# A change to a kernel

A Trainium2 kernel in Tile for eight cores. Each change is traced through the code before it is run; then its result is given, and at the end why.

## The inputs

From the reference program:

~~~python
D_MODEL = 2048
BATCH = 1
SEQ = 256
DEPTH = 1
GRID_W = 64
CTX_LEN = 256
RWKV_HEADS = 16
RWKV_HEAD_DIM = 64
RWKV_WIDTH = RWKV_HEADS * RWKV_HEAD_DIM
DECAY_LORA = 96
ICL_LORA = 96
GATE_LORA = 64
RWKV_GN_EPS = 64e-5
GLA_HEADS = 4
GLA_KEY_DIM = 128
GLA_VAL_DIM = 256
GLA_QK_WIDTH = GLA_HEADS * GLA_KEY_DIM
GLA_V_WIDTH = GLA_HEADS * GLA_VAL_DIM
GLA_GATE_LORA = 16
GLA_TAU = 16.0
GLA_CHUNK = 64
GLA_NORM_EPS = 1e-5
D_FF_RAW = -(-8 * D_MODEL // 3)
D_FF = -(-D_FF_RAW // 256) * 256
NORM_EPS = 1e-6
RWKV_SPLITS = (RWKV_WIDTH, RWKV_WIDTH, RWKV_WIDTH, DECAY_LORA, DECAY_LORA, ICL_LORA, ICL_LORA, GATE_LORA)
GLA_SPLITS = (GLA_QK_WIDTH, GLA_QK_WIDTH, GLA_V_WIDTH, GLA_V_WIDTH, GLA_GATE_LORA, GLA_GATE_LORA)
RWKV_IN = sum(RWKV_SPLITS)
MIX_IN = RWKV_IN + sum(GLA_SPLITS)
N_IN = MIX_IN + 2 * D_MODEL
kernel_name = 'hybrid_rwkv7_gla_gated_dit_block'
~~~

The reference program's inputs, by name, type and shape, before any split over the cores:

~~~text
x: bfloat16 [1, 256, 2048]
c: bfloat16 [1, 2048]
ctx: bfloat16 [1, 256, 2048]
c_ctx: bfloat16 [2048]
ada_w: bfloat16 [1, 2048, 12288]
ada_b: bfloat16 [1, 12288]
norm_pre_mix: bfloat16 [1, 2048]
norm_post_mix: bfloat16 [1, 2048]
norm_pre_ffn: bfloat16 [1, 2048]
norm_post_ffn: bfloat16 [1, 2048]
w_in: bfloat16 [1, 2048, 10720]
shift_mu: bfloat16 [1, 3520]
rwkv_w0: bfloat16 [1, 2, 1024]
rwkv_w2: bfloat16 [1, 2, 96, 1024]
rwkv_a0: bfloat16 [1, 2, 1024]
rwkv_a2: bfloat16 [1, 2, 96, 1024]
rwkv_g2: bfloat16 [1, 64, 1024]
rwkv_k_k: bfloat16 [1, 1024]
rwkv_k_a: bfloat16 [1, 1024]
rwkv_r_k: bfloat16 [1, 16, 64]
rwkv_ln_g: bfloat16 [1, 1024]
rwkv_ln_b: bfloat16 [1, 1024]
w_rwkv_up: bfloat16 [1, 1024, 2048]
gla_alpha_up: bfloat16 [1, 2, 16, 512]
gla_alpha_b: bfloat16 [1, 2, 512]
gla_norm_g: bfloat16 [1, 1024]
w_gla_up: bfloat16 [1, 1024, 2048]
w_out: bfloat16 [1, 2048, 2048]
ffn_w_gate: bfloat16 [1, 2048, 5632]
ffn_w_up: bfloat16 [1, 2048, 5632]
ffn_w_down: bfloat16 [1, 5632, 2048]
~~~

## The kernel

This version passes the check below. Parts that the changes do not touch are left out, as marked.

~~~python
import ml_dtypes
import numpy as np
import concourse.bass as bass
from concourse import mybir
GROUPS = [list(range(8))]
AF = mybir.ActivationFunctionType
OP = mybir.AluOpType
BF = mybir.dt.bfloat16
F32 = mybir.dt.float32
EXP_HALF = float(np.exp(-0.5))
def input_shard_spec():
    e = ("core_a", "core_b", "hbm")
    h = ("core_a", "core_b")
    return {
        "rwkv_w0": (None, None, e), "rwkv_a0": (None, None, e),
        "rwkv_w2": (None, None, None, e), "rwkv_a2": (None, None, None, e),
        "rwkv_g2": (None, None, e),
        "rwkv_k_k": (None, e), "rwkv_k_a": (None, e), "rwkv_ln_g": (None, e), "rwkv_ln_b": (None, e),
        "rwkv_r_k": (None, e, None),
        "w_rwkv_up": (None, None, e), "w_gla_up": (None, None, e), "w_out": (None, e, None),
        "ffn_w_gate": (None, None, e), "ffn_w_up": (None, None, e), "ffn_w_down": (None, e, None),
        "gla_alpha_up": (None, None, None, h), "gla_alpha_b": (None, None, h), "gla_norm_g": (None, e),
# ... lines 23 to 39 left out
    ident = np.eye(128, dtype=np.float32)
    headind = np.stack([p < 64, p >= 64], 1).astype(np.float32)
    center = ident - (p[:, None] // 64 == p[None, :] // 64) / 64.0
# ... lines 43 to 57 left out
def kernel(tc, ins, outs):
    nc = tc.nc
    V, S, T, Q = nc.vector, nc.scalar, nc.tensor, nc.gpsimd
    ds = bass.ds
    ins = {k: v[:] for k, v in ins.items()}
# ... lines 63 to 72 left out
    with tc.sbuf_pool(name="wpool", bufs=1) as wp, tc.sbuf_pool(name="tmp", bufs=1) as tp, \
            tc.psum_pool(name="psum", bufs=1) as pp:
        spid = nc.sync.partition_id()
# ... lines 76 to 78 left out
        def sb(shape, dt, name):
            size = int(np.prod(shape[1:])) * (2 if dt == BF else 4)
            if size <= 256:
                return tp.tile(shape, dt, name=name)
            cls = 512
            while cls < size:
                cls *= 2
            for odd in (544, 1056):
                if odd - 32 < size <= odd:
                    cls = odd
            if size > 512 * 10 and cls - size > 2048:
                cls = size
            q = pool_free.setdefault(cls, [])
            now[0] += 1
            if q and (cls > 1056 or now[0] - q[0][1] > 6):
                tag = q.pop(0)[0]
            else:
                pool_n[cls] = pool_n.get(cls, 0) + 1
                tag = f"c{cls}_{pool_n[cls]}"
            t_ = tp.tile(shape, dt, name=name, tag=tag)
            tile_tag[id(t_)] = (cls, tag, t_)
            return t_
        def free(*tiles):
            for t_ in tiles:
                cls, tag, _ = tile_tag.pop(id(t_))
                pool_free[cls].append((tag, now[0]))
        def wt(shape, name):
            return wp.tile(shape, BF, name=name, tag="w", bufs=11)
        def acc(name):
            return pp.tile([128, 512], F32, name=name, tag="acc", bufs=2)
        def sm(name, dt=F32, n=512):
            return pp.tile([128, n], dt, name=name, tag="sm", bufs=6)
        alln = [0]
        def anyps(name):
            alln[0] += 1
            return acc(name) if alln[0] % 4 == 0 else sm(name)
        SYNC = mybir.DependencyInfo(mybir.DependencyClass.Sync, mybir.DependencyReason.DATA)
        def gate(ins_, after):
            if after is not None:
                tc.add_manual_dep(ins_.ins, after.ins.name, SYNC, reason="gate")
        load_gate = [None]
        def ld_(out, in_):
            r = nc.sync.dma_start(out=out, in_=in_)
            gate(r, load_gate[0])
            return r
        def mm(out, lhsT, rhs, start=True, stop=True):
            return T.matmul(out, lhsT, rhs, start=start, stop=stop)
        def tt(out, a, b, op, eng=None):
            (eng or V).tensor_tensor(out, a, b, op=op)
        def ts(out, a, s1, s2, o0, o1, eng=None):
            (eng or V).tensor_scalar(out, a, s1, s2, op0=o0, op1=o1)
        def ts1(out, a, s1, o0, eng=None):
            (eng or V).tensor_scalar(out, a, s1, None, op0=o0)
        def stt(out, a, s, b, o0, o1):
            V.scalar_tensor_tensor(out, a, s, b, op0=o0, op1=o1)
        def act(out, a, f, scale=1.0, bias=0.0, **kw):
            S.activation(out, a, f, bias=bias, scale=scale, **kw)
        def bc(ap, n):
            return ap.unsqueeze(2).broadcast_to([ap.shape[0], ap.shape[1], n])
        class Exchanges:
            def __init__(self, dsts, n):
                self.cm = tc.collective(replica_groups=GROUPS, shared_outs=dsts, sems=n)
                self.cc = self.cm.__enter__()
                self.n = 0
            def send(self, dst, src, **kw):
                rs = self.cc.sems[self.n]
                self.n += 1
                inc = self.cc.remote_dma_broadcast_einops(dst, src, remote_sem=rs, **kw)
                self.cc.wait_inc(rs, inc, acquire=[dst])
            def close(self):
                self.cm.__exit__(None, None, None)
# ... lines 150 to 155 left out
        cst = sb([128, cdata.shape[1]], BF, "cst")
# ... lines 157 to 162 left out
        ident = idt[:]
        def C(name, rows=slice(0, 128)):
            a, b = coff[name]
            return cst[rows, a:b]
        rows = {}
        nrow = {}
        def prm_rows(tile_, name, n, src, eng=None, cols=slice(0, 128)):
            key = id(tile_)
            a = nrow.get(key, 0)
            nrow[key] = a + n
            rows[name] = (tile_, a)
            if eng == "sp":
                ld_(tile_[a:a + n, cols], src)
            else:
                (eng or nc.gpsimd).dma_start(out=tile_[a:a + n, cols], in_=src)
# ... lines 178 to 193 left out
        L = sb([128, 8, 512], BF, "L")
        ex = Exchanges([m1[:], L[:]], 2)
# ... lines 196 to 232 left out
        prmC = sb([128, 64], F32, "prmC")
        def pc(name, j=0, n=1):
            tile_, a = rows[name]
            return (prmA if tile_ is prA else prmB if tile_ is prB else prmC)[:, a + j:a + j + n]
        def ada_cols(ws, name, lo, hi, ps=None):
            n = len(ws)
            for k in range(lo, hi):
                for s_, w in enumerate(ws):
                    for t in range(2):
                        o = (s_ * 2 + t) * 2
                        T.matmul(ps[:, o:o + 2], w[:, k, t * 128:(t + 1) * 128], cT[:, k, :],
                                 start=(k == 0 and o == 0), stop=(k == 15 and o == n * 4 - 2))
        ps = sm("adaps1")
# ... lines 246 to 276 left out
        def dcols(n):
            a = dn[0]
            dn[0] += n
            return dcol[:, a:a + n]
# ... lines 281 to 309 left out
        def sq_act(k, a, b, c):
            act(sqj[:, a:b], xt[k // 2][:, k % 2, a:b], AF.Square, accum_out=ssx[:, k, c:c + 1])
        def sq_dve(k, a, b, c):
            xh = xt[k // 2][:, k % 2, a:b]
            V.scalar_tensor_tensor(sqv[:, 0:b - a], xh, 1.0, xh, op0=OP.mult, op1=OP.mult, accum_out=ssx[:, k, c:c + 1])
        def rs_(k):
            ts(rsx[:, k:k + 1], ssx[:, k, 0:1], ssx[:, k, 1:2], 1.0 / 2048, OP.add, OP.mult)
            Q.tensor_scalar(rsx[:, k:k + 1], rsx[:, k:k + 1], 1e-6, None, op0=OP.add)
            tt(rsx[:, k:k + 1], rsx[:, k:k + 1], mhalf[:, 0:1], OP.pow, Q)
        def scale_(k):
            ts1(xt[k // 2][:, k % 2, :], xt[k // 2][:, k % 2, :], rsx[:, k:k + 1], OP.mult)
        hTs = [wt([128, 8, 512], "hTa"), wt([128, 8, 512], "hTb")]
        def hTk(k, a, b):
            return hTs[k // 8][:, k % 8, a:b]
        tps = {}
        def trans(j, kg):
            ps = sm(f"xtp{j}{kg}", BF, 1024)
            for kq in range(4):
                k = 4 * kg + kq
                for t in range(2):
                    T.transpose(ps[:, kq * 256 + t * 128:kq * 256 + (t + 1) * 128], xt[j][:, t, k * 128:(k + 1) * 128], ident)
            tps[j, kg] = ps
        def evac(j, k, eng):
            o, i_ = hTk(k, j * 256, (j + 1) * 256), tps[j, k // 4][:, (k % 4) * 256:(k % 4 + 1) * 256]
            if eng == "V":
                ts(o, i_, s1[:, j, k:k + 1], b1[:, j, k:k + 1], OP.mult, OP.add)
            else:
                act(o, i_, AF.Identity, scale=s1[:, j, k:k + 1], bias=b1[:, j, k:k + 1])
# ... lines 338 to 351 left out
        warm = sm("warm")
# ... lines 353 to 378 left out
        for kg, eng in ((0, "V"), (1, "S"), (2, "V"), (3, "V")):
# ... lines 380 to 384 left out
        def proj_k(ps, w, ks, lo=0, n=512):
            for k in ks:
                T.matmul(ps[:, 0:n], w[:, k, :], hTk(k, lo, lo + n), start=(k == 0), stop=(k == 15))
# ... lines 388 to 407 left out
        ld_(gl_t[96:100, 4:8], ins["gla_alpha_up"][0, 1].rearrange("(s p) n -> p s n", p=4))
        prm_rows(prC, "ln_g", 1, ins["rwkv_ln_g"], "sp")
        prm_rows(prC, "ln_b", 1, ins["rwkv_ln_b"], "sp")
        prm_rows(prC, "r_k", 1, ins["rwkv_r_k"].rearrange("a h p -> a (h p)"), "sp")
# ... lines 412 to 415 left out
        prm_rows(prC, "npostF", 16, ins["norm_post_ffn"].rearrange("a (k p) -> (a k) p", p=128), "sp")
        hsp = nc.sync.snap(spid // 2)
        wC = wt([128, 2, 16, 128], "wC")
        wD = wt([128, 2, 16, 128], "wD")
        ld_(wC[:, 0], win[:, :, ds(hsp * 128 + 4032, 128)])
        ld_(wD[:, 0], win[:, :, ds(hsp * 128 + 3520, 128)])
        ld_(wC[:, 1], win[:, :, ds(spid * 128 + 4544, 128)])
        ld_(wD[:, 1], win[:, :, ds(spid * 128 + 5568, 128)])
        wG = []
        for j in range(2):
            w = wt([128, 16, 256], f"wG{j}")
            ld_(w[:], win[:, :, ds(spid * 256 + 6624 + 2048 * j, 256)])
            wG.append(w)
        ada2 = []
        for sec in range(2, 6):
            w = wt([128, 16, 256], f"ada{sec}")
            ld_(w[:], ada_v[:, :, ds(spid * 256 + sec * 2048, 256)])
            ada2.append(w)
        pmask = sb([128, 8], F32, "pmask")
        ld_(pmask[:], ptab[ds(spid * 128, 128), :])
        csl = sb([16, 512], BF, "csl")
        ld_(csl[:], seltab[:])
        gind = sb([128, 128], F32, "gind")
        ld_(gind[:], gtab[:])
        xres = sb([128, 512], BF, "xres")
        for g in range(4):
            for t in range(2):
                ld_(xres[32 * g + 16 * t:32 * g + 16 * t + 16, :], ins["x"][0, ds(spid * 16 + t * 128, 16), g * 512:(g + 1) * 512])
        wU = wt([128, 2, 8, 256], "wU")
        ld_(wU[:, 1], ins["w_gla_up"][0].rearrange("(k p) n -> p k n", p=128))
        ld_(wU[:, 0], ins["w_rwkv_up"][0].rearrange("(k p) n -> p k n", p=128))
        wO = wt([128, 2, 2048], "wO")
        ld_(wO[:], ins["w_out"][0].rearrange("(k p) n -> p k n", p=128))
        HP = (slice(0, 64), slice(64, 128))
        def mask(d, j):
            a = coff["masks"][0] + (d * 8 + j) * 64
            return cst[:, a:a + 64]
        def mask_b(d, j, n):
            return mask(d, j).unsqueeze(1).broadcast_to([128, n, 64])
        def c64(ap):
            return ap.rearrange("p (c t) -> p c t", t=64)
        def permuted(ap):
            return ap.rearrange("p (c r) -> p r c", r=4)
        def nat(ap):
            return ap.rearrange("p (r c) -> p r c", r=4)
        def col_rsqrt(ps_ap, n, name, mul, add, maxv=None):
            c_ = sb([128, n], F32, name + "c")
            if maxv is None:
                ts(c_[:], ps_ap, mul, add, OP.mult, OP.add)
            else:
                ts1(c_[:], ps_ap, maxv, OP.max)
            o = sb([128, n], F32, name + "r")
            tt(o[:], c_[:], mhalf[:, 0:n], OP.pow, Q)
            return o
        def shift_a(ps, name, col, segs):
            S.copy(pads[name][:, :, 1:257], ps[:, 0:segs * 256].rearrange("p (s t) -> p s t", t=256))
        def shift_b(cen, name, col, segs):
            pd = pads[name]
            sm_ = sb([128, segs, 256], BF, name + "sum")
            cen = sb([128, segs, 256], BF, name + "cen")
            tt(sm_[:], pd[:, :, 0:256], pd[:, :, 2:258], OP.add)
            ts1(cen[:], pd[:, :, 1:257], omu[:, col:col + 1], OP.mult)
            ts1(sm_[:], sm_[:], hmu[:, col:col + 1], OP.mult)
            out = sb([128, segs * 256], BF, name + "mix")
            tt(out[:].rearrange("p (s t) -> p s t", t=256), sm_[:], cen[:], OP.add)
            free(pd, cen, sm_)
            return out
        def tok64_mm(src, name):
            ps = sm(name + "ps")
            for c in range(8):
                for h in HP:
                    mm(ps[h, c * 64:(c + 1) * 64], src[h, c * 64:(c + 1) * 64], ident[h, h])
            return ps
        def tok64(src, name):
            ps = tok64_mm(src, name)
            o = sb([128, 512], BF, name)
            S.copy(o[:], ps[:])
            return o
        def blockmm(out, lhs, rhs, chunks, start=True, stop=True, oo=0, ro=0):
            for c in chunks:
                for h in HP:
                    mm(out[h, (c - oo) * 64:(c - oo + 1) * 64], lhs[h, c * 64:(c + 1) * 64],
                       rhs[h, (c - ro) * 64:(c - ro + 1) * 64], start=start, stop=stop)
# ... lines 499 to 512 left out
        ps = sm("kss")
# ... lines 514 to 519 left out
        def tw_(d):
            tw = sb([48, 2, 512], BF, f"d{d}tw")
            act(tw[:], L[0:48, 2 * d:2 * d + 2, :], AF.Tanh)
            dirs[d]["tw"] = tw
        def zw(d):
            ps = sm(f"d{d}zw")
            for s_ in range(2):
                mm(ps[:], w2t[:, d, s_, :], dirs[d]["tw"][:, s_, :], start=(s_ == 0), stop=(s_ == 1))
            ld = sb([128, 512], F32, f"d{d}ld")
            act(ld[:], ps[:], AF.Tanh, scale=0.5, bias=hw0[:, d:d + 1])
            dirs[d]["ld"] = ld
            free(dirs[d]["tw"])
        def za(d):
            ps = sm(f"d{d}za")
            for s_ in range(2):
                mm(ps[:], a2t[:, d, s_, :], L[0:48, 4 + 2 * d + s_, :], start=(s_ == 0), stop=(s_ == 1))
            tha = sb([128, 512], BF, f"d{d}tha")
            act(tha[:], ps[:], AF.Tanh, scale=0.5, bias=ha0[:, d:d + 1])
            an = sb([128, 512], BF, f"d{d}an")
            ts(an[:], tha[:], -0.5, -0.5, OP.mult, OP.add, Q)
            dirs[d].update(tha=tha, an=an)
        def be0_(d):
            be0 = sb([128, 512], BF, f"d{d}be0")
            tt(be0[:], kk[:], dirs[d]["an"][:], OP.mult)
            dirs[d]["be0"] = be0
            free(dirs[d]["an"])
        def scan_(d):
            ld = dirs[d]["ld"]
            ts(ld[:], ld[:], -0.5 * EXP_HALF, -0.5 * EXP_HALF, OP.mult, OP.add)
            b = sb([128, 512], F32, f"d{d}b")
            if d == 0:
                V.tensor_tensor_scan(b[:], reset[:], ld[:], 0.0, op0=OP.mult, op1=OP.add)
            else:
                V.tensor_tensor_scan(b[:, ::-1], reset[:], ld[:, ::-1], 0.0, op0=OP.mult, op1=OP.add)
            dirs[d]["b"] = b
        def exps(d):
            D = dirs[d]
# ... lines 557 to 565 left out
        def kd_(d):
            D = dirs[d]
            fk = sb([128, 512], BF, f"d{d}fk")
            ts(fk[:], D["tha"][:], hka, oka, OP.mult, OP.add)
            kd = sb([128, 512], BF, f"d{d}kd")
            tt(kd[:], km[:], fk[:], OP.mult)
            D.update(kd=kd)
            free(D["tha"], fk)
        def albe(d):
            D = dirs[d]
            al = sb([128, 512], BF, f"d{d}al")
            tt(c64(al[:]), c64(kk[:]), D["Wprev"], OP.mult)
            be = sb([128, 512], BF, f"d{d}be")
            tt(be[:], D["be0"][:], D["Em"][:], OP.mult)
            D.update(al=al, be=be)
            free(D["be0"])
        def ka_(d):
            D = dirs[d]
            ka = sb([128, 512], BF, f"d{d}ka")
            tt(ka[:], D["kd"][:], D["Em"][:], OP.mult)
            D.update(ka=ka)
            free(D["Em"])
        def rho_(d):
            D = dirs[d]
            rho = sb([128, 256], BF, f"d{d}rho")
            tt(c64(rho[:]), c64(rm[:]), D["Win"], OP.mult)
            D.update(rho=rho)
            free(Eps[d])
        def NT_mm(d):
            D = dirs[d]
            D["NTp"] = sm(f"e{d}NT")
            blockmm(D["NTp"], D["be"], D["al"], A8)
        def NT_ev(d):
            D = dirs[d]
            NT = sb([128, 512], BF, f"e{d}NTs")
            tt(c64(NT[:]), c64(D["NTp"][:]), mask_b(d, 0, 8), OP.mult)
            tt(c64(NT[:]), c64(NT[:]), C("ident2").unsqueeze(1).broadcast_to([128, 8, 64]), OP.add)
            TbT = sb([128, 512], BF, f"e{d}TbT0")
            tt(c64(TbT[:]), c64(NT[:]), mask_b(d, 2, 8), OP.mult)
            D.update(NT=NT, TbT=TbT)
        def Tb0(d):
            D = dirs[d]
            D["Tb"] = tok64(D["TbT"], f"e{d}Tb")
        def LK_(d):
            D = dirs[d]
            ps = sm(f"e{d}LK")
            blockmm(ps, D["ka"], D["al"], A8)
            LK = sb([128, 512], BF, f"e{d}LKs")
            tt(c64(LK[:]), c64(ps[:]), mask_b(d, 0, 8), OP.mult)
            D["LK"] = LK
        def M_(d):
            D = dirs[d]
            ps = sm(f"e{d}M")
            blockmm(ps, D["ka"], D["rho"], X4, oo=4, ro=4)
            for c in X4:
                for h in HP:
                    mm(ps[h, 256 + (c - 4) * 64:256 + (c - 3) * 64], D["be"][h, c * 64:(c + 1) * 64], D["rho"][h, (c - 4) * 64:(c - 3) * 64])
            M = sb([128, 512], BF, f"e{d}Ms")
            tt(c64(M[:]), c64(ps[:]), mask_b(d, 1, 8), OP.mult)
            D["M"] = M
        def tk(d, a, b):
            D = dirs[d]
            if a == "al":
                D["AZ"] = sb([128, 8, 2, 64], BF, f"e{d}AZ")
                ps = tok64_mm(D[a], f"e{d}{b}")
                S.copy(D["AZ"][:, :, 0, :], c64(ps[:]))
            else:
                D[b] = tok64(D[a], f"e{d}{b}")
            if a != "be":
                free(D[a])
        def Z_(d):
            D = dirs[d]
            ps = sm(f"e{d}Z")
            blockmm(ps, D["LK"], vtok, A8)
            S.copy(D["AZ"][:, :, 1, :], c64(ps[:]))
            free(D["LK"])
        def lev_W(d, l):
            D = dirs[d]
            ps = sm(f"i{d}{l}W")
            blockmm(ps, D["NT"], D["Tb"], A8)
            W = sb([128, 512], BF, f"i{d}{l}Ws")
            tt(c64(W[:]), c64(ps[:]), mask_b(d, 3 + l, 8), OP.mult)
            D["W"] = W
        def lev_T(d, l):
            D = dirs[d]
            W, Tb, TbT = D["W"], D["Tb"], D["TbT"]
            if l < 4:
                ps = sm(f"i{d}{l}T")
                blockmm(ps, TbT, W, A8)
                nb = sb([128, 512], BF, f"i{d}{l}nb")
                S.copy(nb[:], ps[:])
            ps = sm(f"i{d}{l}TT")
            blockmm(ps, W, TbT, A8)
            nT = sb([128, 512], BF, f"i{d}{l}nT")
            S.copy(nT[:], ps[:])
            free(W, TbT)
            if l < 4:
                free(Tb)
                D["Tb"] = nb
            D["TbT"] = nT
        def f_AU(d, hf):
            D = dirs[d]
            if hf == 0:
                D["AU"] = sb([128, 8, 2, 64], BF, f"f{d}AU")
            ps = sm(f"f{d}AU{hf}")
            for c in range(4 * hf, 4 * hf + 4):
                o = (c - 4 * hf) * 128
                for h in HP:
                    mm(ps[h, o:o + 128], D["TbT"][h, c * 64:(c + 1) * 64], D["AZ"][h, c].rearrange("p a b -> p (a b)"))
            (S.copy if hf == 0 else V.tensor_copy)(D["AU"][:, 4 * hf:4 * hf + 4].rearrange("p a b c -> p (a b c)"), ps[:])
        identrow = sb([128, 512], BF, "identrow")
        Q.tensor_copy(c64(identrow[:]), C("ident2").unsqueeze(1).broadcast_to([128, 8, 64]))
        def f_P(d):
            D = dirs[d]
# ... lines 680 to 684 left out
            PT = sb([128, 512], BF, f"f{d}PTs")
            S.copy(PT[:], ps[:])
            D["PT"] = PT
        def f_R(d):
            D = dirs[d]
# ... lines 690 to 698 left out
        G = dict()
        gdir = [dict(), dict()]
        def g_z(d):
            ps = sm(f"gz{d}")
            for s_ in range(4):
                mm(ps[:], gl_t[96:100, 4 * d + s_, :], L[96:100, 4 * d + s_, :], start=(s_ == 0), stop=(s_ == 3))
            gdir[d]["z"] = ps
        def g_sp():
            for d in range(2):
                ps = gdir[d]["z"]
                sp = sb([128, 512], F32, f"gsp{d}")
                act(sp[:, 0:256], ps[:, 0:256], AF.Softplus, scale=-1.0, bias=nab[:, d:d + 1])
                act(permuted(sp[:, 256:512]), nat(ps[:, 256:512]), AF.Softplus, scale=-1.0, bias=nab[:, d:d + 1])
                gdir[d]["sp"] = sp
        def g_scan(d):
            sp = gdir[d]["sp"]
            cx = sb([128, 257], F32, f"g{d}cx")
            cb = sb([128, 256], F32, f"g{d}cb")
            if d == 0:
                Q.memset(cx[:, 256:257], 0.0)
                V.tensor_tensor_scan(cx[:, 0:256][:, ::-1], onesb[:], sp[:, 0:256][:, ::-1], 0.0, op0=OP.mult, op1=OP.add)
                V.tensor_tensor_scan(cb[:], reset[:, 0:256], sp[:, 256:512], 0.0, op0=OP.mult, op1=OP.add)
            else:
                Q.memset(cx[:, 0:1], 0.0)
                V.tensor_tensor_scan(cx[:, 1:257], onesb[:], sp[:, 0:256], 0.0, op0=OP.mult, op1=OP.add)
                V.tensor_tensor_scan(cb[:, ::-1], reset[:, 0:256], sp[:, 256:512][:, ::-1], 0.0, op0=OP.mult, op1=OP.add)
            gdir[d].update(cx=cx, cb=cb)
        def g_rb(d):
            cb = gdir[d]["cb"]
            mid = 31 if d == 0 else 32
            rb = sb([128, 256], F32, f"g{d}rb")
            tt(c64(rb[:]), c64(cb[:]), c64(cb[:])[:, :, mid:mid + 1].broadcast_to([128, 4, 64]), OP.subtract, Q)
            gdir[d]["rb"] = rb
        def g_exp(d):
            E_ = gdir[d]
            cx, cb, rb = E_["cx"], E_["cb"], E_["rb"]
            mid, end = (31, 63) if d == 0 else (32, 0)
            cxe = cx[:, 1:257] if d == 0 else cx[:, 0:256]
            exx = sb([128, 256], BF, f"g{d}ex")
            act(exx[:], cxe, AF.Exp, scale=-1.0 / 16)
            eq = sb([128, 256], BF, f"g{d}eq")
            ek = sb([128, 256], BF, f"g{d}ek")
            act(eq[:], rb[:], AF.Exp, scale=-1.0 / 16)
            act(ek[:], rb[:], AF.Exp, scale=1.0 / 16)
            m_ = c64(cb[:])[:, :, mid]
            e_ = c64(rb[:])[:, :, end]
            fac = sb([128, 4], F32, f"g{d}fac")
            f0 = sb([128, 4], F32, f"g{d}f0")
            act(f0[:], m_, AF.Exp, scale=-1.0 / 16)
            Q.memset(fac[:], 0.0)
            if d == 0:
                tt(fac[:, 0:3], e_[:, 0:3], m_[:, 1:4], OP.add, Q)
            else:
                tt(fac[:, 1:4], e_[:, 1:4], m_[:, 0:3], OP.add, Q)
            act(fac[:], fac[:], AF.Exp, scale=-1.0 / 16)
            E_.update(exx=exx, eq=eq, ek=ek, fac=fac, f0=f0)
            free(E_["sp"], cx, cb, rb)
        def g_kx(d):
            E_ = gdir[d]
            kx = sb([128, 512], BF, f"g{d}kx")
            tt(kx[:, 0:256], G["gk"][:, 0:256], E_["exx"][:], OP.mult, Q)
            tt(kx[:, 256:512], G["gk"][:, 256:512], E_["ek"][:], OP.mult, Q)
            E_["kx"] = kx
            free(E_["exx"], E_["ek"])
        def g_qx(d):
            E_ = gdir[d]
            qx = sb([128, 256], BF, f"g{d}qx")
            tt(qx[:], G["gq"][:], E_["eq"][:], OP.mult, Q)
            E_["qx"] = qx
            free(E_["eq"])
        def g_kt(d):
            E_ = gdir[d]
            ps = sm(f"g{d}kt")
            for t in range(4):
                mm(ps[:, t * 128:(t + 1) * 128], E_["kx"][:, t * 128:(t + 1) * 128], ident)
            kt = sb([128, 4, 128], BF, f"g{d}kts")
            S.copy(kt[:], ps[:].rearrange("p (t v) -> p t v", v=128))
            E_["kt"] = kt
        def g_k(a, b):
            if a == 0:
                G["psk"] = acc("p_gk")
            proj_k(G["psk"], wC[:, 0], range(a, b))
            if b == 16:
                gk = sb([128, 512], BF, "gk")
                S.copy(gk[:, 0:256], G["psk"][:, 0:256])
                S.copy(permuted(gk[:, 256:512]), nat(G["psk"][:, 256:512]))
                G["gk"] = gk
        def g_v(a, b):
            if a == 0:
                G["psv"] = acc("p_gv")
            proj_k(G["psv"], wC[:, 1], range(a, b))
            if b == 16:
                gvm = sb([128, 512], BF, "gvm")
                S.copy(gvm[:, 0:256], G["psv"][:, 0:256])
                S.copy(permuted(gvm[:, 256:512]), nat(G["psv"][:, 256:512]))
                G["gvm"] = gvm
# ... lines 795 to 805 left out
        def g_q(a, b):
            if a == 0:
                G["psq"] = acc("p_gq")
            proj_k(G["psq"], wD[:, 0], range(a, b), 256, 256)
            if b == 16:
                gq = sb([128, 256], BF, "gq")
                act(permuted(gq[:]), nat(G["psq"][:, 0:256]), AF.Copy, scale=float(128 ** -0.5))
                G["gq"] = gq
# ... lines 814 to 835 left out
        def g_zero():
            G["att"] = sb([128, 2, 2, 2, 64], BF, "att")
            Q.memset(G["att"][:], 0.0)
            G["gve"] = [sb([128, 2, 128], BF, "gve0"), sb([128, 2, 128], BF, "gve1")]
            for e in range(2):
                Q.memset(G["gve"][e][HP[1 - e]], 0.0)
        def g_out():
            ps = sm("g2ps")
            for s_ in range(8):
                mm(ps[:, 0:256], gl_t[64:72, s_, :], L[64:72, s_, 256:512], start=(s_ == 0), stop=(s_ == 7))
            G["out"] = gout = sb([128, 256], BF, "gout")
            S.copy(gout[:], ps[:, 0:256])
            free(L)
        cords = [[0, 1, 2, 3], [3, 2, 1, 0]]
        def g_S(d, i):
            D = gdir[d]
# ... lines 852 to 863 left out
            D[f"s{cord[i]}"] = s_
        def g_o():
            ops = sm("o_gla")
            for pr in range(2):
                o = ops[:, pr * 128:(pr + 1) * 128]
                for d in range(2):
                    mm(o, G["gvt"][:, 2 + pr, :], G["att"][:, d, pr].rearrange("p a b -> p (a b)"), d == 0, False)
                for e in range(2):
                    c = 2 * pr + e
                    for d in range(2):
                        mm(ops[:, c * 64:(c + 1) * 64], gdir[d][f"s{c}"][:], gdir[d]["qx"][:, c * 64:(c + 1) * 64], False, d == 1 and e == 1)
            gsq = sb([128, 256], BF, "gsq")
            act(gsq[:], ops[:, 0:256], AF.Square)
            og = sb([128, 256], F32, "og")
            stt(og[:], ops[:, 0:256], pc("ng"), G["gsil"][:], OP.mult, OP.mult)
            G.update(gsq=gsq, og=og)
        def g_ss():
            ps = sm("gss")
            for t in range(2):
                mm(ps[:, t:t + 1], G["gsq"][:, t * 128:(t + 1) * 128], onesb[:, 0:1])
            gss = sb([128, 2], F32, "gss_s")
            V.tensor_copy(gss[:], ps[:, 0:2])
            exB.send(gsa[:], gss[:], repeat="R p a -> S p R a")
        def g_rs():
            gsm = sb([128, 2, 8], F32, "gsm")
            tt(gsm[:], gsa[:].rearrange("p r a -> p a r"), pmask[:].unsqueeze(1).broadcast_to([128, 2, 8]), OP.mult)
            gst = sb([128, 2], F32, "gst")
            V.reduce_sum(gst[:], gsm[:], axis=mybir.AxisListType.X)
            G["grs"] = col_rsqrt(gst[:], 2, "grs", 1.0 / 256, 1e-5)
        yb_op = [None]
        def g_y():
            grb = sb([128, 2, 128], BF, "grb")
            ts1(grb[:], bc(G["grs"][:], 128), 0.5, OP.mult)
            ps = sm("grbp")
            for t in range(2):
                mm(ps[:, t * 128:(t + 1) * 128], grb[:, t, :], ident)
            yb = sb([128, 256], BF, "yb")
            yb_op[0] = V.tensor_tensor(nat(yb[:]), permuted(G["og"][:]), permuted(ps[:, 0:256]), op=OP.mult)
            exB.send(YB[:], yb[:], repeat="R p f -> S p R f")
        gth2 = [sb([128, 2, 256], BF, f"gate{j}") for j in range(2)]
        gps = {}
        def gate_mm(j, a, b):
            if a == 0:
                gps[j] = acc(f"p_gate{j}")
            for i in range(a, b):
                t, k = i // 16, i % 16
                T.matmul(gps[j][:, t * 256:(t + 1) * 256], wG[j][:, k, t * 128:(t + 1) * 128], hTk(k, 256, 512), start=(k == 0), stop=(k == 15))
            if b == 32:
                act(gth2[j][:], gps[j][:].rearrange("p (t f) -> p t f", t=2), AF.Tanh, scale=0.5)
        m2 = sb([128, 8, 8], F32, "m2")
        gsa = sb([128, 8, 2], F32, "gsa")
        YB = sb([128, 8, 256], BF, "YB")
        YA = sb([128, 8, 256], BF, "YA")
        fill = []
        def F(n=1):
            for _ in range(n):
                if fill:
                    fill.pop(0)()
        tw_(0)
        za(0)
# ... lines 924 to 928 left out
        ps = sm("knb")
        for t in range(4):
            mm(ps[:, t * 128:(t + 1) * 128], rnb[:, 2 * t:2 * t + 2, :].rearrange("p a b -> p (a b)"), ident)
        scan_(0)
        kk = sb([128, 512], BF, "kk")
        stt(kk[:], km[:], pc("k_k"), ps[:], OP.mult, OP.mult)
        free(sqk, rnb)
        zw(1)
# ... lines 937 to 946 left out
        shift_a(vps, "v", 2, 2)
        fill += [lambda i=i: g_k(i, i + 1) for i in range(16)]
        fill += [lambda i=i: g_q(i, i + 2) for i in range(0, 16, 2)]
        fill += [lambda i=i: g_v(i, i + 1) for i in range(16)]
        fill += [lambda i=i: g_g(i, i + 2) for i in range(0, 16, 2)]
        g_z(0)
        g_z(1)
# ... lines 954 to 958 left out
        albe(1)
        lev_W(0, 0)
        F(1)
        NT_mm(1)
        lev_T(0, 0)
        NT_ev(1)
        F(3)
        Tb0(1)
        g_scan(0)
        lev_W(0, 1)
        F(2)
        shift_a(rps, "r", 0, 1)
        kd_(0)
        lev_T(0, 1)
        lev_W(1, 0)
        g_scan(1)
        g_rb(0)
# ... lines 976 to 979 left out
        lev_T(1, 0)
        F(2)
        lev_W(1, 1)
        lev_T(0, 2)
        g_exp(0)
        g_exp(1)
        F(6)
        vm = shift_b(None, "v", 2, 2)
        lev_W(0, 3)
        lev_T(1, 1)
        F(2)
        tk(0, "al", "at")
        LK_(0)
# ... lines 993 to 1046 left out
        for D in dirs:
# ... lines 1048 to 1052 left out
        for i in range(8):
            for d in range(2):
                D = dirs[d]
                c = order[d][i]
                cs = slice(c * 64, (c + 1) * 64)
                D[f"S{i}"] = St[d]
                if i < 7:
# ... lines 1060 to 1066 left out
                    nS = sb([128, 64], BF, f"S{d}{i}")
                    ts1(nS[:], ps[:, cs], D["Wc"][:, c:c + 1], OP.mult)
                    St[d] = nS
                F(1)
        gates = [lambda j=j, i=i: gate_mm(j, i, i + 4) for j in range(2) for i in range(0, 32, 4)]
        yps = sm("yps")
        for x_ in range(4):
            c = x_ + 4
            cs = slice(c * 64, (c + 1) * 64)
            xs = slice(x_ * 64, (x_ + 1) * 64)
            for d in range(2):
                D = dirs[d]
                i = order[d].index(c)
                for h in HP:
                    mm(yps[h, xs], vtok[h, cs], D["M"][h, xs], d == 0, False)
                    mm(yps[h, xs], D["AU"][h, c, 1], D["M"][h, 256 + x_ * 64:256 + (x_ + 1) * 64], False, False)
                    mm(yps[h, xs], D[f"S{i}"][h, :], D["Rh"][h, xs], False, d == 1)
        g_o()
        fill += gates
        a2ps = sm("adaps2")
        fill += [lambda i=i: ada_cols(ada2, "2", i, i + 4, a2ps) for i in range(0, 16, 4)]
        ysb = sb([128, 256], BF, "ysb")
        V.tensor_copy(ysb[:], yps[:, 0:256])
        ksum = sb([128, 256], BF, "ksum2")
        tt(ksum[:], dirs[0]["kd"][:, 256:512], dirs[1]["kd"][:, 256:512], OP.add)
        F(1)
        ps = sm("ycp")
        mm(ps[:, 0:256], C("center"), ysb[:])
        g_ss()
        ysq = sb([128, 256], BF, "ysq")
        act(ysq[:], ps[:, 0:256], AF.Square)
        rk = sb([128, 256], BF, "rk")
        stt(rk[:], rm[:], pc("r_k"), ksum[:], OP.mult, OP.mult)
        ps2 = sm("bon")
        ps3 = sm("yvar")
        F(1)
        for t in range(2):
            mm(ps3[:, 2 * t:2 * t + 2], ysq[:, t * 128:(t + 1) * 128], C("headmean"))
        yr = col_rsqrt(ps3[:, 0:4], 4, "yr", 1.0, 64e-5)
        mm(ps2[:, 0:256], C("headones"), rk[:])
        F(2)
        yc = sb([128, 256], F32, "yc")
        ts1(yc[:], ps[:, 0:256], pc("ln_g"), OP.mult)
        bonus = sb([128, 256], BF, "bonus")
        tt(bonus[:], ps2[:, 0:256], vm[:, 256:512], OP.mult)
        ts1(bonus[:], bonus[:], pc("ln_b"), OP.add)
        yrb = sb([128, 4, 64], BF, "yrb")
        V.tensor_copy(yrb[:], bc(yr[:], 64))
        ps = sm("yrbp")
        for t in range(2):
            mm(ps[:, t * 128:(t + 1) * 128], yrb[:, 2 * t:2 * t + 2, :].rearrange("p a b -> p (a b)"), ident)
        F(2)
        tt(yc[:], yc[:], ps[:, 0:256], OP.mult)
        tt(yc[:], yc[:], bonus[:], OP.add)
        ya = sb([128, 256], BF, "ya")
        tt(ya[:], yc[:], G["out"][:], OP.mult)
        g_rs()
        exB.send(YA[:], ya[:], repeat="R p f -> S p R f")
# ... lines 1125 to 1127 left out
        mod2 = sb([128, 8], F32, "mod2")
        tt(mod2[:], a2ps[:, 0:16].rearrange("p (a b) -> p a b", b=2)[:, :, 0], pc("adab", 4, 8), OP.add)
        load_gate[0] = yb_op[0]
        exB.send(m2[:], mod2[:], repeat="R p a -> S p R a")
        exB.close()
        for D in gdir:
            free(D["kx"], D["qx"], D["kt"])
        free(ysb, ysq, yc, yrb, bonus, G["out"], ksum, rk, rm, vm, km, kk, vtok)
        free(*[G[n] for n in ("gk", "gq", "gvt", "att", "og", "gsq", "gsil")])
        for D in dirs:
# ... lines 1138 to 1140 left out
        wF = [[None] * 4, [None] * 4]
        def load_F(hf, q):
            w = wt([128, 4, 2, 352], f"wF{hf}{q}")
            ld_(w[:, :, 0, :], gv[:, 4 * q:4 * q + 4, hf * 352:hf * 352 + 352])
            ld_(w[:, :, 1, :], uv[:, 4 * q:4 * q + 4, hf * 352:hf * 352 + 352])
            wF[hf][q] = w
        wN = []
        dv = ins["ffn_w_down"][0]
        KD = [(0, 128), (128, 128), (256, 96), (352, 128), (480, 128), (608, 96)]
        def load_N(j):
            w = wt([128, 2, 2048], f"wN{j}")
            for i in range(2):
                a, n = KD[2 * j + i]
                ld_(w[0:n, i], dv[a:a + n])
            wN.append(w)
        for q in range(4):
            load_F(0, q)
        mT = sb([128, 2, 256], BF, "mT")
        mb = sb([128, 2, 256], F32, "mb")
        ma = sb([128, 2, 256], F32, "ma")
        for j, Y in ((0, YA), (1, YB)):
            ps = acc(f"p_up{j}")
            for t in range(2):
                for k in range(8):
                    T.matmul(ps[:, t * 256:(t + 1) * 256], wU[:, j, k, t * 128:(t + 1) * 128], Y[:, k, :], start=(k == 0), stop=(k == 7))
            pv = ps[:].rearrange("p (a b) -> p a b", b=256)
            if j == 0:
                stt(mb[:], gth2[j][:], 1.0, pv, OP.add, OP.mult)
            else:
                for t in range(2):
                    tk_ = slice(t * 128, t * 128 + 128)
                    stt(ma[:, :, tk_], gth2[j][:, :, tk_], 1.0, pv[:, :, tk_], OP.add, OP.mult)
                    tt(mT[:, :, tk_], ma[:, :, tk_], mb[:, :, tk_], OP.add)
        free(ma, mb, YA, YB, *gth2)
        def sec2(j):
            return m2[:, :, 2 * j:2 * j + 2]
        def k16(ap):
            return ap.rearrange("p (r t) -> p r t", t=2)
        gxc = sb([128, 128], BF, "gxc")
        sh2 = sb([128, 16], F32, "sh2")
        s2 = sb([128, 16], F32, "s2")
        RB = [sb([128, 512], BF, f"RB{j}") for j in range(4)]
        gr = sb([16, 512], BF, "gxr")
        csum = sb([128, 4], F32, "csum")
        xS = sb([128, 512], F32, "xS")
        junk = sb([128, 512], BF, "junk")
        def mod_cols():
            tt(k16(gxc[:, 0:16]), sec2(0), k16(pc("npost", 0, 16)), OP.mult)
            tt(k16(gxc[:, 16:32]), sec2(3), k16(pc("npostF", 0, 16)), OP.mult)
            ts1(k16(s2[:]), sec2(2), 1.0, OP.add)
            tt(gxc[:, 32:48], s2[:], pc("npreF", 0, 16), OP.mult)
            V.tensor_copy(k16(gxc[:, 48:64]), sec2(1))
            ptg = sm("gxt", BF, 1024)
            for j in range(4):
                T.transpose(ptg[0:16, 128 * j:128 * j + 128], gxc[:, 16 * j:16 * j + 16], ident)
            V.tensor_copy(gr[:], ptg[0:16, 0:512])
        def mod_rows():
            act(junk[:], xres[:], AF.Square, accum_out=csum[:, 3:4])
            for j in (0, 2, 3, 1):
                ps = sm(f"gxb{j}")
                for c in range(4):
                    mm(ps[:, c * 128:(c + 1) * 128], csl[:, c * 128:(c + 1) * 128], gr[:, 128 * j:128 * j + 128])
                if j in (0, 3):
                    V.tensor_copy(RB[j][:], ps[:])
                else:
                    S.copy(RB[j][:], ps[:])
            tt(xS[:], xres[:], RB[2][:], OP.mult)
        zlast = [None]
        def token_reduce(name, kt, lhs, rhs, scale, ex, rcv, mid=None):
            part = sb([128, 4, 2, 512], BF, "part")
            zp = sm(name + "z")
            for fg in range(4):
                for t in range(2):
                    ps = acc(f"{name}{fg}{t}") if t == 0 else sm(f"{name}{fg}{t}")
                    for k in range(kt):
                        T.matmul(ps[:], lhs(k, t), rhs(k, fg), start=(k == 0), stop=(k == kt - 1))
                    if t == 0:
                        act(part[:, fg, t], ps[:], AF.Copy, scale=scale)
                    else:
                        ts1(part[:, fg, t], ps[:], scale, OP.mult)
                ex.send(rcv[:, fg], part[:, fg], rearrange="R (S q) t f -> S (R q) t f")
            if mid is not None:
                mid()
            for fg in range(4):
                for t in range(2):
                    zlast[0] = T.matmul(zp[32 * fg:32 * fg + 32, :], C("sel")[:, t * 32:(t + 1) * 32], rcv[:, fg, t],
                                        start=(t == 0), stop=(t == 1))
            free(part, rcv)
            return zp
        rcv = sb([128, 4, 2, 512], BF, "rcv")
        H2 = [sb([128, 8, 8, 32], BF, "H2a"), sb([128, 8, 8, 32], BF, "H2b")]
        mod_cols()
        ex = Exchanges([rcv[:], H2[0][:], H2[1][:]], 6)
        z = token_reduce("wo", 2, lambda k, t: mT[:, k, t * 128:(t + 1) * 128], lambda k, g: wO[:, k, g * 512:(g + 1) * 512], 0.5, ex, rcv, mod_rows)
        load_gate[0] = zlast[0]
        for q in range(3):
            load_F(1, q)
        u = sb([128, 512], F32, "u")
        uS = sb([128, 512], F32, "uS")
        jv = sb([128, 512], BF, "jv")
        tt(u[:], z[:], RB[0][:], OP.mult)
        act(junk[:], z[:], AF.Square, accum_out=csum[:, 0:1])
        act(junk[:], u[:], AF.Square, accum_out=csum[:, 1:2])
        V.scalar_tensor_tensor(jv[:], u[:], 2.0, xres[:], op0=OP.mult, op1=OP.mult, accum_out=csum[:, 2:3])
        ps = sm("rzsp")
        mm(ps[:, 0:4], gind[:], csum[:])
        rz = col_rsqrt(ps[:, 0:1], 1, "rz", 1.0 / 2048, 1e-6)
        sg = sb([128, 4], F32, "sg")
        ts1(sg[:], ps[:, 0:4], 1.0 / 2048, OP.mult)
        ts1(sg[:, 3:4], sg[:, 3:4], 1e-6, OP.add)
        tt(uS[:], u[:], RB[2][:], OP.mult)
        t1 = sb([128, 2], F32, "t1")
        ts(t1[:, 0:1], sg[:, 1:2], rz[:], sg[:, 2:3], OP.mult, OP.add)
        ts(t1[:, 1:2], t1[:, 0:1], rz[:], sg[:, 3:4], OP.mult, OP.add)
        ts1(t1[:, 1:2], t1[:, 1:2], 1e-6, OP.max)
        r2 = sb([128, 1], F32, "r2")
        tt(r2[:], t1[:, 1:2], mhalf[:, 0:1], OP.pow, Q)
        yS = sb([128, 512], F32, "yS")
        hn = sb([128, 512], BF, "hn")
        h2 = [sb([128, 8, 32], BF, "h2a"), sb([128, 8, 32], BF, "h2b")]
        hs = [slice(0, 256), slice(256, 512)]
        for hf in range(2):
            stt(yS[:, hs[hf]], uS[:, hs[hf]], rz[:], xS[:, hs[hf]], OP.mult, OP.add)
        for hf in range(2):
            stt(hn[:, hs[hf]], yS[:, hs[hf]], r2[:], RB[3][:, hs[hf]], OP.mult, OP.add)
            ps = sm(f"hnt{hf}", BF, 1024)
            for c in range(2):
                o = hf * 256 + c * 128
                T.transpose(ps[:, c * 128:(c + 1) * 128], hn[:, o:o + 128], ident)
            load_gate[0] = S.copy(h2[hf][:].rearrange("p (g c) i -> p g c i", c=2), ps[:, 0:256].rearrange("p (c g i) -> p g c i", c=2, g=4))
            ex.send(H2[hf][:], h2[hf][:], repeat="R p k i -> S p R k i")
        ex.close()
        x2 = sb([128, 512], F32, "x2")
        stt(x2[:], u[:], rz[:], xres[:], OP.mult, OP.add)
        rcv2 = sb([128, 4, 2, 512], BF, "rcv2")
        XO = [sb([128, 8, 256], BF, "XOa"), sb([128, 8, 256], BF, "XOb")]
        ex = Exchanges([rcv2[:], XO[0][:], XO[1][:]], 6)
        free(u, uS, xS, yS, hn, jv)
        load_F(1, 3)
        for j in range(3):
            load_N(j)
        load_gate[0] = None
        def rhs2(k):
            return H2[k % 4 // 2][:, :, (k // 4) * 2 + k % 2, :].rearrange("p r (t q) -> p t r q", t=2)
        korder = [k for k in range(16) if k % 4 < 2] + [k for k in range(16) if k % 4 >= 2]
        actT = sb([128, 6, 256], BF, "actT")
        for j in range(6):
            n = KD[j][1]
            a = (j % 3) * 128
            def ffmm(ps, gu, ks):
                for k in ks:
                    T.matmul(ps[0:n, 0:256], wF[j // 3][k // 4][:, k % 4, gu, a:a + n], rhs2(k), start=(k == korder[0]), stop=(k == korder[-1]))
            ps = anyps(f"ff{j}")
            if j == 0:
                pu = anyps("ff0u")[:, 0:256]
                ffmm(ps, 0, korder[:8])
                ffmm(pu, 1, korder[:8])
                ffmm(ps, 0, korder[8:])
                ffmm(pu, 1, korder[8:])
            else:
                pu = ps[:, 256:512]
                ffmm(ps, 0, korder)
                ffmm(pu, 1, korder)
            fth = sb([128, 256], F32, f"fth{j}")
            act(fth[0:n], ps[0:n, 0:256], AF.Tanh, scale=0.5)
            stt(fth[0:n], fth[0:n], 1.0, ps[0:n, 0:256], OP.add, OP.mult)
            stt(actT[0:n, j, :], fth[0:n], 0.5, pu[0:n], OP.mult, OP.mult)
            free(fth)
        free(*H2)
        def dl(k, t):
            return actT[0:KD[k][1], k, t * 128:(t + 1) * 128]
        def dr(k, g):
            return wN[k // 2][0:KD[k][1], k % 2, g * 512:(g + 1) * 512]
        z = token_reduce("dn", 6, dl, dr, 1.0, ex, rcv2)
        u3 = sb([128, 512], F32, "u3")
        act(junk[:], z[:], AF.Square, accum_out=csum[:, 0:1])
        tt(u3[:], z[:], RB[1][:], OP.mult)
        ps = sm("rfsp")
        mm(ps[:, 0:1], gind[:], csum[:, 0:1])
        rf = col_rsqrt(ps[:, 0:1], 1, "rf", 1.0 / 2048, 1e-6)
        xo = [sb([128, 256], BF, "xoa"), sb([128, 256], BF, "xob")]
        for hf in range(2):
            stt(xo[hf][:], u3[:, hs[hf]], rf[:], x2[:, hs[hf]], OP.mult, OP.add)
            ex.send(XO[hf][:], xo[hf][:], repeat="R p f -> S p R f")
        ex.close()
        ov = outs[0][0].rearrange("(t r q) (g h f) -> h g t q r f", t=2, r=8, g=4, h=2)
        for hf in range(2):
            for g in range(4):
                for t in range(2):
                    eng = nc.sync if t == 0 else nc.scalar
                    eng.dma_start(out=ov[hf, g, t], in_=XO[hf][32 * g + 16 * t:32 * g + 16 * t + 16])
        ms.__exit__(None, None, None)
~~~

## The check

Each version is built for the chip and then run in the instruction-level simulator with its race detector on. The run must end, and the outputs must be finite and agree with the reference within bounds. A version can fail by a data race, a semaphore race, a deadlock, NaN or inf, wrong values, a read of memory that it has not written, or a refusal by the build. The simulator fills memory that was never written with NaN and refuses most reads of bytes that still belong to an earlier tile. Tile gives a tile its slot at its first write; tiles of one tag take their slots in the order in which the code first writes them, while other ready work may be reordered; a deadlock over slots is found when the kernel is built. The race detector takes semaphore waits and drains, with what follows from them, as order. Queue order serves between TensorE's matmuls and transposes, except in the row-tile case below; on another engine it does not order a compute instruction's write after an earlier compute instruction's read, whatever the distance. It also counts as data races, when nothing orders them, two engines on one PSUM bank and 32-partition quadrant, reads included; two matmuls from different row tiles of one tiling mode into one bank and quadrant; and two Pool instructions in which different Q7 cores both read or both write the same 16 partitions, the cores being counted from each operand's start partition. A wait on an engine's compute instruction covers its earlier compute instructions. Most reads of SBUF or PSUM bytes last written under another tensor's name are refused, padding included.

## Change 1, to the kernel above

~~~diff
--- before.py
+++ after.py
@@ -439,8 +439,7 @@
         ld_(gind[:], gtab[:])
         xres = sb([128, 512], BF, "xres")
         for g in range(4):
-            for t in range(2):
-                ld_(xres[32 * g + 16 * t:32 * g + 16 * t + 16, :], ins["x"][0, ds(spid * 16 + t * 128, 16), g * 512:(g + 1) * 512])
+            ld_(xres[32 * g:32 * g + 32, :], ins["x"][0, ds(spid * 32, 32), g * 512:(g + 1) * 512])
         wU = wt([128, 2, 8, 256], "wU")
         ld_(wU[:, 1], ins["w_gla_up"][0].rearrange("(k p) n -> p k n", p=128))
         ld_(wU[:, 0], ins["w_rwkv_up"][0].rearrange("(k p) n -> p k n", p=128))
@@ -962,11 +961,11 @@
         NT_mm(1)
         lev_T(0, 0)
         NT_ev(1)
-        F(3)
+        F(4)
         Tb0(1)
         g_scan(0)
         lev_W(0, 1)
-        F(2)
+        F(3)
         shift_a(rps, "r", 0, 1)
         kd_(0)
         lev_T(0, 1)
@@ -983,7 +982,7 @@
         lev_T(0, 2)
         g_exp(0)
         g_exp(1)
-        F(6)
+        F(9)
         vm = shift_b(None, "v", 2, 2)
         lev_W(0, 3)
         lev_T(1, 1)
@@ -1081,32 +1080,33 @@
                     mm(yps[h, xs], vtok[h, cs], D["M"][h, xs], d == 0, False)
                     mm(yps[h, xs], D["AU"][h, c, 1], D["M"][h, 256 + x_ * 64:256 + (x_ + 1) * 64], False, False)
                     mm(yps[h, xs], D[f"S{i}"][h, :], D["Rh"][h, xs], False, d == 1)
-        g_o()
-        fill += gates
         a2ps = sm("adaps2")
-        fill += [lambda i=i: ada_cols(ada2, "2", i, i + 4, a2ps) for i in range(0, 16, 4)]
+        ada = [lambda i=i: ada_cols(ada2, "2", i, i + 2, a2ps) for i in range(0, 16, 2)]
+        fill += gates[:8]
+        for i in range(8):
+            fill += [gates[8 + i], ada[i]]
         ysb = sb([128, 256], BF, "ysb")
         V.tensor_copy(ysb[:], yps[:, 0:256])
         ksum = sb([128, 256], BF, "ksum2")
         tt(ksum[:], dirs[0]["kd"][:, 256:512], dirs[1]["kd"][:, 256:512], OP.add)
         F(1)
-        ps = sm("ycp")
-        mm(ps[:, 0:256], C("center"), ysb[:])
-        g_ss()
+        psc = sm("ycp")
+        mm(psc[:, 0:256], C("center"), ysb[:])
         ysq = sb([128, 256], BF, "ysq")
-        act(ysq[:], ps[:, 0:256], AF.Square)
+        act(ysq[:], psc[:, 0:256], AF.Square)
         rk = sb([128, 256], BF, "rk")
         stt(rk[:], rm[:], pc("r_k"), ksum[:], OP.mult, OP.mult)
+        g_o()
         ps2 = sm("bon")
         ps3 = sm("yvar")
-        F(1)
         for t in range(2):
             mm(ps3[:, 2 * t:2 * t + 2], ysq[:, t * 128:(t + 1) * 128], C("headmean"))
         yr = col_rsqrt(ps3[:, 0:4], 4, "yr", 1.0, 64e-5)
         mm(ps2[:, 0:256], C("headones"), rk[:])
+        g_ss()
         F(2)
         yc = sb([128, 256], F32, "yc")
-        ts1(yc[:], ps[:, 0:256], pc("ln_g"), OP.mult)
+        ts1(yc[:], psc[:, 0:256], pc("ln_g"), OP.mult)
         bonus = sb([128, 256], BF, "bonus")
         tt(bonus[:], ps2[:, 0:256], vm[:, 256:512], OP.mult)
         ts1(bonus[:], bonus[:], pc("ln_b"), OP.add)
@@ -1155,6 +1155,10 @@
             wN.append(w)
         for q in range(4):
             load_F(0, q)
+        def tnat(ap):
+            return ap.rearrange("p (s t q) -> p s t q", t=2, q=16)
+        def tout(ap):
+            return ap.rearrange("p (t s q) -> p s t q", t=2, q=16)
         mT = sb([128, 2, 256], BF, "mT")
         mb = sb([128, 2, 256], F32, "mb")
         ma = sb([128, 2, 256], F32, "ma")
@@ -1168,9 +1172,8 @@
                 stt(mb[:], gth2[j][:], 1.0, pv, OP.add, OP.mult)
             else:
                 for t in range(2):
-                    tk_ = slice(t * 128, t * 128 + 128)
-                    stt(ma[:, :, tk_], gth2[j][:, :, tk_], 1.0, pv[:, :, tk_], OP.add, OP.mult)
-                    tt(mT[:, :, tk_], ma[:, :, tk_], mb[:, :, tk_], OP.add)
+                    stt(ma[:, t], gth2[j][:, t], 1.0, pv[:, t], OP.add, OP.mult)
+                    tt(tout(mT[:, t]), tnat(ma[:, t]), tnat(mb[:, t]), OP.add)
         free(ma, mb, YA, YB, *gth2)
         def sec2(j):
             return m2[:, :, 2 * j:2 * j + 2]
@@ -1190,12 +1193,12 @@
             ts1(k16(s2[:]), sec2(2), 1.0, OP.add)
             tt(gxc[:, 32:48], s2[:], pc("npreF", 0, 16), OP.mult)
             V.tensor_copy(k16(gxc[:, 48:64]), sec2(1))
+        def mod_rows():
+            act(junk[:], xres[:], AF.Square, accum_out=csum[:, 3:4])
             ptg = sm("gxt", BF, 1024)
             for j in range(4):
                 T.transpose(ptg[0:16, 128 * j:128 * j + 128], gxc[:, 16 * j:16 * j + 16], ident)
             V.tensor_copy(gr[:], ptg[0:16, 0:512])
-        def mod_rows():
-            act(junk[:], xres[:], AF.Square, accum_out=csum[:, 3:4])
             for j in (0, 2, 3, 1):
                 ps = sm(f"gxb{j}")
                 for c in range(4):
@@ -1206,6 +1209,12 @@
                     S.copy(RB[j][:], ps[:])
             tt(xS[:], xres[:], RB[2][:], OP.mult)
         zlast = [None]
+        def tblk(ap, t):
+            return ap[:, t * 128:(t + 1) * 128]
+        def warm_(n):
+            w_ = sm("warm")
+            for _ in range(n):
+                mm(w_[:], ident, cst[:, 0:512])
         def token_reduce(name, kt, lhs, rhs, scale, ex, rcv, mid=None):
             part = sb([128, 4, 2, 512], BF, "part")
             zp = sm(name + "z")
@@ -1231,10 +1240,11 @@
         H2 = [sb([128, 8, 8, 32], BF, "H2a"), sb([128, 8, 8, 32], BF, "H2b")]
         mod_cols()
         ex = Exchanges([rcv[:], H2[0][:], H2[1][:]], 6)
-        z = token_reduce("wo", 2, lambda k, t: mT[:, k, t * 128:(t + 1) * 128], lambda k, g: wO[:, k, g * 512:(g + 1) * 512], 0.5, ex, rcv, mod_rows)
+        z = token_reduce("wo", 2, lambda k, t: tblk(mT[:, k], t), lambda k, g: wO[:, k, g * 512:(g + 1) * 512], 0.5, ex, rcv, mod_rows)
         load_gate[0] = zlast[0]
-        for q in range(3):
+        for q in range(2):
             load_F(1, q)
+        warm_(5)
         u = sb([128, 512], F32, "u")
         uS = sb([128, 512], F32, "uS")
         jv = sb([128, 512], BF, "jv")
@@ -1244,6 +1254,7 @@
         V.scalar_tensor_tensor(jv[:], u[:], 2.0, xres[:], op0=OP.mult, op1=OP.mult, accum_out=csum[:, 2:3])
         ps = sm("rzsp")
         mm(ps[:, 0:4], gind[:], csum[:])
+        warm_(10)
         rz = col_rsqrt(ps[:, 0:1], 1, "rz", 1.0 / 2048, 1e-6)
         sg = sb([128, 4], F32, "sg")
         ts1(sg[:], ps[:, 0:4], 1.0 / 2048, OP.mult)
@@ -1270,18 +1281,20 @@
             load_gate[0] = S.copy(h2[hf][:].rearrange("p (g c) i -> p g c i", c=2), ps[:, 0:256].rearrange("p (c g i) -> p g c i", c=2, g=4))
             ex.send(H2[hf][:], h2[hf][:], repeat="R p k i -> S p R k i")
         ex.close()
+        warm_(10)
         x2 = sb([128, 512], F32, "x2")
         stt(x2[:], u[:], rz[:], xres[:], OP.mult, OP.add)
         rcv2 = sb([128, 4, 2, 512], BF, "rcv2")
         XO = [sb([128, 8, 256], BF, "XOa"), sb([128, 8, 256], BF, "XOb")]
         ex = Exchanges([rcv2[:], XO[0][:], XO[1][:]], 6)
         free(u, uS, xS, yS, hn, jv)
+        load_F(1, 2)
         load_F(1, 3)
         for j in range(3):
             load_N(j)
         load_gate[0] = None
         def rhs2(k):
-            return H2[k % 4 // 2][:, :, (k // 4) * 2 + k % 2, :].rearrange("p r (t q) -> p t r q", t=2)
+            return H2[k % 4 // 2][:, :, (k // 4) * 2 + k % 2, :]
         korder = [k for k in range(16) if k % 4 < 2] + [k for k in range(16) if k % 4 >= 2]
         actT = sb([128, 6, 256], BF, "actT")
         for j in range(6):
@@ -1304,11 +1317,11 @@
             fth = sb([128, 256], F32, f"fth{j}")
             act(fth[0:n], ps[0:n, 0:256], AF.Tanh, scale=0.5)
             stt(fth[0:n], fth[0:n], 1.0, ps[0:n, 0:256], OP.add, OP.mult)
-            stt(actT[0:n, j, :], fth[0:n], 0.5, pu[0:n], OP.mult, OP.mult)
+            stt(tout(actT[0:n, j, :]), tnat(fth[0:n]), 0.5, tnat(pu[0:n]), OP.mult, OP.mult)
             free(fth)
         free(*H2)
         def dl(k, t):
-            return actT[0:KD[k][1], k, t * 128:(t + 1) * 128]
+            return tblk(actT[0:KD[k][1], k], t)
         def dr(k, g):
             return wN[k // 2][0:KD[k][1], k % 2, g * 512:(g + 1) * 512]
         z = token_reduce("dn", 6, dl, dr, 1.0, ex, rcv2)
@@ -1323,10 +1336,9 @@
             stt(xo[hf][:], u3[:, hs[hf]], rf[:], x2[:, hs[hf]], OP.mult, OP.add)
             ex.send(XO[hf][:], xo[hf][:], repeat="R p f -> S p R f")
         ex.close()
-        ov = outs[0][0].rearrange("(t r q) (g h f) -> h g t q r f", t=2, r=8, g=4, h=2)
+        ov = outs[0][0].rearrange("(r i) (g h f) -> h g i r f", r=8, g=4, h=2)
         for hf in range(2):
             for g in range(4):
-                for t in range(2):
-                    eng = nc.sync if t == 0 else nc.scalar
-                    eng.dma_start(out=ov[hf, g, t], in_=XO[hf][32 * g + 16 * t:32 * g + 16 * t + 16])
+                eng = nc.sync if g % 2 == 0 else nc.scalar
+                eng.dma_start(out=ov[hf, g], in_=XO[hf][32 * g:32 * g + 32])
         ms.__exit__(None, None, None)
~~~

### Trace

1. Hunks in order.
   - `xres`: four loads of 32 rows at `ds(spid * 32, 32)` replace eight of 16 rows.
   - `F(3)`→`F(4)`, `F(2)`→`F(3)`, `F(6)`→`F(9)`: five fill items run earlier.
   - Tail of the mixer: `g_o()` and `g_ss()` move later, one `F(1)` goes, `ycp` is bound to `psc`, and the ada lambdas become eight pieces interleaved with the last eight gates (PSUM tags "sm" and "acc").
   - `tnat`/`tout`: new views; `mT` is written permuted.
   - `ptg` and `gr` move from `mod_cols` to `mod_rows`.
   - `tblk`, `warm_`: new helpers; `warm_` writes an "sm" tile from `ident` and `cst`.
   - `load_F(1, 2)` moves behind the `h2` gate (tag "w", 11 slots).
   - `rhs2` drops its rearrange; `actT` is written permuted; the output view and its DMAs change.

2. Does the token order agree end to end? The send in `token_reduce` uses `"R (S q) t f -> S (R q) t f"`, so core S gets rows S*16+q of block t. In the new write, `tout` maps (s,t,q) to column t*128+s*16+q, and `tnat` reads token s*32+t*16+q. For s=0,t=0,q=0 both are 0. For s=3,t=1,q=5, token 117 goes to column 181, which is block 1 row 53 = 3*16+5, so core 3. For s=7,t=1,q=15, token 255 goes to column 255. The select matmul writes `zp[32 * fg:32 * fg + 32]`. The old `xres` row 32g+16t+q matched z, which fixes the select as giving row 16t+q. Core S's row i=16t+q is now token 32S+i, and `xres` loads row 32g+i from `spid*32+i`. The two agree.

3. The second half: core R sends `h2`, 32 columns i, into `H2[:, R, k, i]`. The new `rhs2` is [128, 8, 32], enumerating r*32+i, the natural token, over 256 columns, as wide as `ps[0:n, 0:256]`. `fth` and `pu` are thus natural, and the last `stt` permutes into `actT` as in step 2; `tblk` takes columns t*128 to t*128+128. For j=0 `pu` is a separate tile sliced 0:256, and for j=5 it is `ps[:, 256:512]`, n=96. Both are 256 wide, so the split 8×2×16 holds.

4. Output: `XO` is [128, 8, 256] with `"R p f -> S p R f"`, so row 32g+i, slot R is token 32R+i, feature g*512+h*256+f. The view `"(r i) (g h f) -> h g i r f"` indexed `[hf, g]` is [32, 8, 256], i r f. Last trip hf=1,g=3: rows 96 to 127, features 1792 to 2047. Eight DMAs cover 8×32×8×256 = 524288 elements, the whole output, with no overlap and a contiguous last dimension.

5. Are the new operands legal? `tout(mT[:, t])` has free dims 8,2,16 with steps 16,128,1, all inside a 256-element row, so no later dim steps a partition. The Trainium skill describes a DVE layout with three 3-D patterns and counts channels apart from the steps; three free dims fit. `pu` is the only PSUM tensor input of the last `stt`, which meets the skill's limit of one. The output is bf16 in SBUF, where narrow writes are fine. `mT[:, t]` now selects the feature block instead of the token half; t=0,1 covers both blocks, all 256 columns each.

6. Fills pulled forward: the first items are sixteen `g_k`, eight `g_q`, sixteen `g_v`, eight `g_g`. `F` pops in order and stops on an empty list, so the sequence of `acc` tiles is unchanged; `g_k` writes `gk` at its sixteenth item, never later than before. The projections read `hTk` and weights already loaded. Whether unseen fill items exist cannot be seen.

7. Mixer tail, "sm" tiles in order of first write: `yps`, `ycp`, `o_gla`, `yvar`, `bon`, `gss`, then `adaps2` or `yrbp`. The seventh takes `yps`'s slot, released by the copy into `ysb`. `o_gla` is released by `gsq` and `og`, `yvar` by `yr`, all emitted earlier. None needs a later PE instruction, so no slot cycle forms. Does any old use of `ps` lose its tile? The mm, the Square and the `yc` line all say `psc`; the next `ps` is `yrbp`. `g_ss` reads `gsq`, emitted in `g_o` ahead of it, and still precedes `g_rs`; the `exB` order is still gsa before YA.

8. Is every ada piece issued before `mod2` reads `a2ps`? The eight pieces cover k 0..15 in steps of 2, start at k=0,o=0 and stop at k=15. The list now has 8+16 = 24 entries against 20, and the printed tail pops 5 instead of 6. The drain that follows is in left-out lines 1125 to 1127; it must run `g_y` and the remaining fills. Whether it drains by count is not shown, so this stays a residual risk. Interleaving itself is harmless: the gates write "acc" banks and ada its own bank, so `first_mm` of one cannot clear the other's bits.

9. `mod_rows` now writes `ptg` and `gr` before the `gxb` matmuls. `gxc` columns 0 to 63 are written by `mod_cols`, which is called first, and the four transposes read exactly those 64. "sm" order becomes four wo tiles, `gxt`, four `gxb`, `woz`; each earlier one has a printed reader before the next reuse. `zp` takes its slot at its first write, after `mid()`.

10. `warm_`: `w_` is [128,512] F32, one bank; lhsT is `ident`, rhs is `cst[:, 0:512]`, bf16. `masks` alone spans 16 blocks of 64 columns or more, so 512 columns exist in `cst`, loaded in left-out lines. Neither tile is freed in the printed code. Repeated `start=True` writes to one bank are in PE order, and the tile has no reader, so its release follows the last matmul. Live beside it are `woz`, `rzsp` or the `hnt` tiles, fewer than six. A repeated name also occurs with "part", built twice.

11. `load_F(1, 2)` still follows (1,1) and precedes (1,3), so "w" tiles keep their order. Its gate is the second `h2` copy, which needs `wF` nowhere, so no cycle; `wF[1][2]` exists before j=3 reads it.

12. Weighing: the riskiest new access is the permuted write of `mT` and `actT`, closed by `"R (S q) t f -> S (R q) t f"` together with the matching `xres` load and output view. The one open point is the hidden drain of step 8, with nothing printed against it. The forecast is a pass.

Verdict before the run: it passes the check (chance of passing: 86 in 100).

### Result

The version was refused by the build.

~~~text
AssertionError: scalar_tensor_tensor: out lowers to [[1536, 128], [16, 8], [128, 2], [1, 16]], which has 3 free dimensions of more than one element; the compiler back end takes at most two besides the partition dimension (contiguous dimensions merge: slice or rearrange the operand so that they do, or issue one scalar_tensor_tensor per outer index) (the compiler back end: "ScalarTensorTensor instruction requires 2D or 3D inputs")
~~~

## Trying a fix

The message refuses the output of a `scalar_tensor_tensor`: beside `[1536, 128]` it has three free dimensions. The row of `actT` is 6 × 256 = 1536 elements, so the line is `stt(tout(actT[0:n, j, :]), ...)`, at a j whose n is 128. `tout` turns columns t*128+s*16+q into s, t, q with steps 16, 128, 1 and counts 8, 2, 16; none merge. The change's `tout` around this output set it off; step 5 called three free dimensions legal. A repair must keep the token permutation with at most two free dimensions per operand. One `stt` per t does so: output steps 16 and 1 merge, and both inputs have steps 32 and 1. The permuted `mT` write is a `tensor_tensor`, and its `stt` into `ma[:, t]` has one free dimension; no other printed `stt` has the slip.

~~~diff
--- before.py
+++ after.py
@@ -1318,5 +1318,6 @@
             act(fth[0:n], ps[0:n, 0:256], AF.Tanh, scale=0.5)
             stt(fth[0:n], fth[0:n], 1.0, ps[0:n, 0:256], OP.add, OP.mult)
-            stt(tout(actT[0:n, j, :]), tnat(fth[0:n]), 0.5, tnat(pu[0:n]), OP.mult, OP.mult)
+            for t in range(2):
+                stt(tout(actT[0:n, j, :])[:, :, t, :], tnat(fth[0:n])[:, :, t, :], 0.5, tnat(pu[0:n])[:, :, t, :], OP.mult, OP.mult)
             free(fth)
         free(*H2)
~~~

Each of the two instructions writes 8 × 16 = 128 columns, t*128 to t*128+127, and together they fill all 256 columns that `dl` reads. The values and their places stay those of the change, and `pu` remains the only PSUM input. No tile is added. What remains is what the refusal hid: the slot order of the "sm" tiles, the unread `warm_` tiles and the left-out drain of the fill list. The printed lines give none of these a fault, so a pass is likely. Chance of passing: 84 in 100.

The patched version passed the check.

The pass confirms that two instructions per j satisfy the build, and that the rest of the change, hidden until then, passes as a whole; no hunk was tested alone, and the patched version was not run on a chip. For the check, the patch cures the fault. It keeps the change but needs one more `stt` per j: twelve write `actT` instead of six. The t, r, q order could instead be restored in `rhs2`, with plain `actT` writes.

## Why change 1 failed

The message states the rule that decides the case: a `scalar_tensor_tensor` takes at most two free dimensions of more than one element, after contiguous neighbours merge. Before the change `rhs2` carried the permutation as a matmul operand, with `.rearrange("p r (t q) -> p t r q", t=2)`, so the last `stt` wrote the plain slice `actT[0:n, j, :]`, one contiguous run.

On a chip. The build refuses this version, so no program exists and nothing reaches a chip.

The trace in hindsight. Step 5 failed. It asked whether the operands are legal, wrote out the free dims of `tout(mT[:, t])`, the output of the `tt`, and concluded "three free dims fit."

The Trainium skill's page on DVE scalar operands names a layout of three 3-D patterns, `s3s3d3_tt`, and says that it has no immediates. The refused line passes the immediate 0.5, so that layout could not be assumed for it. Step 5 treated the `tt` and the `stt` as one case.

Step 3 checked the width of the `actT` write and the order of its tokens, and "the split 8×2×16 holds" says nothing of legality. The diff showed the warning sign: the kernel kept this permutation in the matmul operand of `rhs2` and wrote a plain slice with `stt`, and the change swapped the two. Step 12 named the permuted write as the riskiest access, but took the token order as enough to close it and left step 8 as the one open point. The patched version passed with the tail of step 8 unchanged.

The token arithmetic of steps 2 to 4 holds.

To carry over. When a change permutes or reshapes an operand of a `scalar_tensor_tensor`, lower each operand to step and count pairs, merge contiguous neighbours, and count what is left: more than two free dimensions of more than one element is refused. A limit known for one instruction's layout should not be lent to another.
